# A change to a kernel

A Trainium2 kernel in Tile. Each change is traced through the code before it is run; then its result is given, and at the end why.

## The inputs

From the reference program:

~~~python
D_MODEL = 1024
BATCH = 1
SEQ = 256
DEPTH = 4
CHUNK = 64
Q_BLOCK = 128
N_MIXERS = 3
MLA_HEADS = 16
QK_NOPE = 64
QK_ROPE = 32
V_HEAD = 64
Q_LORA = 384
KV_LORA = 256
ROPE_THETA = 10000.0
CONV_WIDTH = 31
POOL_WINDOWS = (2, 4, 8, 16)
POOL_GROUPS = len(POOL_WINDOWS)
D_FF = 4 * D_MODEL
NORM_EPS = 1e-6
NEG_INF = -1e30
kernel_name = "hybrid_mla_conformer_pool_trunk"
_first_inputs = setup_inputs
_narrow_inputs = setup_inputs
~~~

The reference program's inputs, by name, type and shape:

~~~text
x: float32 [1, 256, 1024]
c: float32 [1, 1024]
positions: int32 [1, 256]
ada_w: float32 [4, 1024, 6144]
ada_b: float32 [4, 6144]
norm_g: float32 [4, 4, 1024]
mla_w_dq: float32 [2, 1024, 384]
mla_q_norm_g: float32 [2, 384]
mla_w_uq: float32 [2, 384, 1536]
mla_w_dkv: float32 [2, 1024, 288]
mla_kv_norm_g: float32 [2, 256]
mla_w_ukv: float32 [2, 256, 2048]
mla_w_o: float32 [2, 1024, 1024]
conv_w_pw1: float32 [1, 1024, 2048]
conv_b_pw1: float32 [1, 2048]
conv_w_dw: float32 [1, 31, 1024]
conv_b_dw: float32 [1, 1024]
conv_ln_g: float32 [1, 1024]
conv_ln_b: float32 [1, 1024]
conv_w_pw2: float32 [1, 1024, 1024]
conv_b_pw2: float32 [1, 1024]
pool_w: float32 [1, 4, 256, 256]
pool_b: float32 [1, 4, 256]
pool_scale: float32 [1, 1024]
ffn_w1: float32 [4, 1024, 4096]
ffn_w2: float32 [4, 4096, 1024]
~~~

## The kernel

This version passes the check below. Parts that the changes do not touch are left out, as marked.

~~~python
import math
from contextlib import ExitStack
import numpy as np
import concourse.bass as bass
import concourse.tile as tile
from concourse import mybir
from concourse.masks import make_identity
from concourse._compat import with_exitstack
F32 = mybir.dt.float32
F32R = mybir.dt.float32r
I32 = mybir.dt.int32
BF16 = mybir.dt.bfloat16
AF = mybir.ActivationFunctionType
ALU = mybir.AluOpType
AX = mybir.AxisListType
PSUM = bass.MemoryType.PSUM
P = 128
D = 1024
S = 256
NT = S // P
KT = D // P
DEPTH = 4
HEADS = 16
NOPE = 64
ROPE = 32
VH = 64
QL = 384
KVL = 256
QKD = NOPE + ROPE
CHUNK = 64
CW = 31
EPS = 1e-6
NEG = -1e30
HG = 4
NG = HEADS // HG
NFC = 16
SCALE = 1.0 / math.sqrt(QKD)
NRAW = 5
NADA = 4
NHL = 6
MV = (2, 4, 6)
LATE = 1
GFREE = 2
CF = 14
@with_exitstack
def tile_trunk(ctx: ExitStack, tc: tile.TileContext, x, cT, pos, invf, ada_w, ada_bg,
# ... lines 47 to 50 left out
    V = nc.vector
    A = nc.scalar
    G = nc.gpsimd
    T = nc.tensor
    cp = ctx.enter_context(tc.tile_pool(name="cp", bufs=1))
    raws = ctx.enter_context(tc.tile_pool(name="raws", bufs=NRAW))
    araws = ctx.enter_context(tc.tile_pool(name="araws", bufs=NADA))
    his = ctx.enter_context(tc.tile_pool(name="his", bufs=NHL))
    los = ctx.enter_context(tc.tile_pool(name="los", bufs=NHL))
    act = ctx.enter_context(tc.tile_pool(name="act", bufs=1))
    tmp = ctx.enter_context(tc.tile_pool(name="tmp", bufs=2))
    sm = ctx.enter_context(tc.tile_pool(name="sm", bufs=4))
    ps = ctx.enter_context(tc.tile_pool(name="ps", bufs=1, space=PSUM))
    dr = ctx.enter_context(tc.tile_pool(name="dr", bufs=3, space=bass.MemoryType.DRAM))
    def bank(tag, name):
        return ps.tile([P, 512], F32, tag=tag, name=name, bufs={"y": 4, "h": 3, "ada": 1}[tag])
    ctx.enter_context(tc.manual_schedule(engines={mybir.EngineType.SP}))
    ct_in = cp.tile([P, KT], F32, name="ct_in")
    nc.sync.dma_start(ct_in, cT)
    cp.tile([P, 16], F32, name="align_c")
    xs = cp.tile([P, NT, D], F32, name="xs")
    pos_sb = cp.tile([P, NT], I32, name="pos_sb")
    bg = cp.tile([P, 2, 512], F32, name="bg")
    G.memset(bg, 0.0)
    ident = cp.tile([P, P], F32, name="ident")
    make_identity(nc, ident)
    mhalf = cp.tile([P, 1], F32, name="mhalf")
    G.memset(mhalf, -0.5)
    ones_c = cp.tile([P, 32], F32, name="ones_c")
    G.memset(ones_c, 1.0)
    ones_f = cp.tile([P, P], F32, name="ones_f")
    G.memset(ones_f, 1.0)
    pick = cp.tile([40, 8], F32R, name="pick")
# ... lines 84 to 86 left out
    sh_cols = cp.tile([P, 40], F32, name="sh_cols")
    G.memset(sh_cols, 0.0)
    ones_r = cp.tile([1, P], F32R, name="ones_r")
    V.tensor_copy(ones_r, ones_f[0:1])
    c_act = cp.tile([P, KT, 32], F32, name="c_act")
    A.activation(c_act, ct_in.unsqueeze(2).to_broadcast([P, KT, 32]), AF.Silu)
    sm.tile([P, 40], F32, tag="align_s", name="align_s", bufs=1)
    HALF = (slice(0, 512), slice(512, 1024))
    def rsqrt_eps(*ms, eng=None):
        v = sm.tile([P, 1], F32, tag="v", name="v")
        if len(ms) == 1:
            G.tensor_scalar(v, ms[0], EPS, None, ALU.add)
        elif eng is V:
            line("dve", V.tensor_scalar(v, ms[0], ms[1], EPS, ALU.add, ALU.add))
        else:
            G.tensor_scalar(v, ms[0], ms[1], EPS, ALU.add, ALU.add)
        r = sm.tile([P, 1], F32, tag="r", name="r")
        gate["pow"] = G.tensor_tensor(r, v, mhalf, op=ALU.pow)
        return r
    last = {}
    def line(eng, ins):
        if eng in last:
            nosync(ins, last[eng])
        last[eng] = ins
        return ins
    def sq(src, n, acc):
        junk = tmp.tile([P, 512], BF16, tag="junk", name="junk", bufs=1)
        return A.activation(junk[:, :src.shape[-1]], src, AF.Square, scale=1.0 / math.sqrt(n),
                            accum_out=acc)
    gate = {"act": None, "dve": None, "pool": None, "pe": None, "free": 0}
    def nosync(ins, behind):
        tc.add_manual_dep(ins.ins, behind.ins.name,
                          mybir.DependencyInfo(mybir.DependencyClass.NoSync,
                                               mybir.DependencyReason.DATA),
                          reason="after the chain")
    def after(ins, eng):
        if gate[eng] is not None and -12 < gate["free"] <= 0:
            nosync(ins, gate[eng])
    fetched = {}
    def fetch(src):
        raw = raws.tile([P, D], F32, tag="raw", name="raw")[0:src.shape[0], 0:src.shape[1]]
        nc.sync.dma_start(raw, src)
        fetched[(src.tensor.name, src.offset)] = raw
    loaded = {}
    def load(src, pre=None, lined=False):
        key = (src.tensor.name, src.offset)
        if key in loaded:
            return loaded.pop(key)
        o = (slice(0, src.shape[0]), slice(0, src.shape[1]))
        if key not in fetched:
            fetch(src)
        raw = fetched.pop(key)
        if pre is not None:
            pre(raw)
        h = his.tile([P, D], F32R, tag="hi", name="hi")[o]
        l = los.tile([P, D], F32R, tag="lo", name="lo")[o]
        put = (lambda ins, eng: line(eng, ins)) if lined else after
        put(A.copy(h, raw), "act")
        put(V.tensor_tensor(l, raw, h.bitcast(F32), op=ALU.subtract), "dve")
        gate["free"] -= 1
        return h, l
# ... lines 148 to 150 left out
    units = []
    scope = [None]
    grp = {}
    def ada_fetch(n):
        for _ in range(n):
            if nfetched[0] == len(todo):
                return
            i, g, k = todo[nfetched[0]]
            nfetched[0] += 1
            raw = araws.tile([P, 2048], F32, tag="araw", name="araw")
            nc.sync.dma_start(raw, ada_w[i, g, k])
            units.append((i, g, k, raw))
            if k == 5:
                nc.sync.dma_start(bg[0:P:32], ada_bg[i, g])
    ALL = range(KT)
    def ada(n, vec=()):
        for _ in range(n):
            if not units:
                ada_fetch(1)
            if not units:
                return
            i, g, k, raw = units.pop(0)
            if k == 0:
                grp.clear()
            if k in vec:
                ck = c_act[:, k, 0:1]
                first = "acc" not in grp
                if first:
                    grp["acc"] = sum_tiles()
                for h, acc in enumerate(grp["acc"]):
                    sl = slice(D * h, D * h + D)
                    if first:
                        V.tensor_scalar(acc, raw[:, sl], ck, None, ALU.mult)
                    else:
                        V.scalar_tensor_tensor(acc, raw[:, sl], ck, acc,
                                               op0=ALU.mult, op1=ALU.add)
            else:
                ada_mm(c_act[:, k, :], [raw[:, D * h:D * h + D] for h in range(2)],
                       k == KT - 1 and "acc" not in grp)
            if k == KT - 1:
                ada_flush(True)
                row = act.tile([P, 512], F32, tag=f"row{g}", name=f"row{g}",
                               bufs=2 if g == 1 else 1)
                V.tensor_tensor(row, grp["pt"], bg[:, 0], op=ALU.add)
                if g == 1:
                    V.tensor_tensor(row, row, bg[:, 1], op=ALU.mult)
                else:
                    V.scalar_tensor_tensor(row[64:], row[64:], 1.0, bg[64:, 1],
                                           op0=ALU.add, op1=ALU.mult)
                rows[(i, g)] = row
    def sum_tiles():
        if scope[0] is None:
            return [tmp.tile([P, D], F32, tag="xa", name="acc") for _ in range(2)]
        t = scope[0].tile([P, 2 * D], F32, tag="acc", name="acc", bufs=1)
        return [t[:, 0:D], t[:, D:]]
    def ada_flush(stop=False):
        if "acc" in grp:
            ada_mm(ones_c, grp.pop("acc"), stop)
    def ada_mm(lhsT, raw, stop):
        first = "pt" not in grp
        if first:
            grp["pt"] = bank("ada", "adap")
        for j in range(4):
            mm = T.matmul(grp["pt"][32 * j:32 * j + 32, :], lhsT, raw[j // 2][:, HALF[j % 2]],
                          start=first, stop=stop)
            if gate["pe"] is not None:
                nosync(mm, gate["pe"])
        gate["ada"] = mm
    def first_unit(q, u, pt):
        raw = araws.tile([P, 2048], F32, tag="araw", name="araw")
        nc.sync.dma_start(raw, ada_w[0, 0, 2 * q + u])
        for k in range(4):
            T.matmul(pt[32 * k:32 * k + 32, :], c_act[:, 4 * u + k, :],
                     raw[:, 512 * k:512 * k + 512], start=(u == 0), stop=(u == 1))
    def first_cols(q, pt):
        row = tmp.tile([P, 512], F32, tag="v", name="row", bufs=3)
        V.tensor_copy(row, pt)
        b = bank("h", "cols")
        for n in range(4):
            gate["pe"] = T.matmul(b[:, n:n + 1], row[:, n * P:(n + 1) * P], sel,
                                  start=(n == 0), stop=(n == 3), skip_group_check=True)
        c4 = sm.tile([P, 4], F32, tag="c4", name="c4", bufs=2)
        V.tensor_tensor(c4, b[:, 0:4], bias4[:, q], op=ALU.add)
        V.tensor_tensor(c4[:, 2:4], c4[:, 2:4], gain4[:, q], op=ALU.mult)
        return c4
    bias4 = cp.tile([P, 4, 4], F32, name="bias4")
    gain4 = cp.tile([P, 4, 2], F32, name="gain4")
    sel = cp.tile([P, 1], F32, name="sel")
    def first_bias():
        V.tensor_reduce(sel, ident[:, 0:P:32], axis=AX.X, op=ALU.add)
        b = bank("h", "bgc")
        for a in range(2):
            for k in range(4):
                T.matmul(b[:, 16 * a + 4 * k:16 * a + 4 * k + 4], bg[:, a, k * P:(k + 1) * P],
                         ident[:, 0:P:32], start=(a == 0 and k == 0), stop=True,
                         skip_group_check=True)
        src = b[:, 0:32].rearrange("p (a g k t j) -> p a t j g k", a=2, g=2, k=2, t=2, j=2)
        dst = bias4.rearrange("p (j g) (t k) -> p t j g k", j=2, t=2)
        V.tensor_copy(dst[:, 0], src[:, 0, 0])
        V.tensor_scalar(dst[:, 1], src[:, 0, 1], 1.0, None, ALU.add)
        V.tensor_copy(gain4.rearrange("p (j g) k -> p j g k", j=2), src[:, 1, 1])
    bct = {}
    def spread(t, row, j):
        d = dr.tile([2, 512], F32, tag="row", name="rowd")
        ins = nc.gpsimd.dma_start(d, row[64 * j:64 * j + 64:32])
        if gate["pool"] is not None:
            nosync(ins, gate["pool"])
        nc.gpsimd.dma_start(t, d.rearrange("a n -> (a n)").unsqueeze(0).to_broadcast([P, D]))
    def bcast(tag, row, j):
        t = act.tile([P, D], F32, tag=f"bc_{tag}", name=f"bc_{tag}")
        spread(t, row, j)
        bct[tag] = t
    def prep(row):
        bcast("a", row, 1)
        bct["sh"] = row
    def shift_rows():
        row = bct["sh"]
        b = bank("h", "sh_ps")
        for k in range(4):
            T.matmul(b[:, 2 * k:2 * k + 2], row[:, k * P:(k + 1) * P], ident[:, 0:33:32],
                     start=(k == 0), stop=(k == 3), skip_group_check=True)
        for a in (0, 32):
            A.copy(sh_cols[:, a:a + 8].rearrange("p (j k) -> p j k", j=2),
                   b[:, 0:8].rearrange("p (k j) -> p j k", j=2))
        b2 = bank("h", "shT_ps")
        T.transpose(b2[0:40, 0:P], sh_cols, ident)
        st = act.tile([40, P], F32R, tag="shT", name="shT")
        shc = act.tile([P, 64], F32, tag="shc", name="shc", bufs=2)[:, 0:KT]
        A.copy(shc.rearrange("p (j k) -> p j k", j=2),
               b[:, 0:8].rearrange("p (k j) -> p j k", j=2))
        bct["shc"] = shc
        A.copy(st, b2[0:40, 0:P])
        V.tensor_tensor(st[32:40], b2[32:40, 0:P], st[32:40].bitcast(F32), op=ALU.subtract)
        bct["shT"] = st
    def cols(ms):
        return [ms[:, n:n + 1] for n in range(ms.shape[-1])]
    def squares(t):
        ms = sm.tile([P, 2], F32, tag="ms", name="ms")
        for n, sl in enumerate(HALF):
            line("act", sq(xs[:, t, sl], D, ms[:, n:n + 1]))
        return ms
    def scaled(t):
        xa = tmp.tile([P, D], F32, tag="xa", name="xa")
        for h in range(2):
            sl = slice(512 * h, 512 * h + 512)
            line("dve", V.tensor_tensor(xa[:, sl], xs[:, t, sl], bct["a"][:, sl], op=ALU.mult))
        return xa
    def shifts(h, tag):
        b = bank(tag, "hT_ps")
        T.matmul(b, bct["shT"], pick[:, 4 * h:4 * h + 4].unsqueeze(2).to_broadcast([40, 4, P]),
                 start=True, stop=False, skip_group_check=True)
        return b
    def transposed0(xa, r):
        dg = tmp.tile([P, P], F32, tag="dg", name="dg")
        line("act", A.activation(dg, ident, AF.Copy, scale=r))
        bs = []
        for h in range(2):
            b = shifts(h, "h")
            for k in range(4):
                kk = 4 * h + k
                T.matmul(b[:, k * P:(k + 1) * P], xa[:, kk * P:(kk + 1) * P], dg,
                         start=False, stop=True, skip_group_check=True)
            bs.append(b.rearrange("p (k t) -> p k t", k=4))
        return bs
    def transposed1(r, hi, lo):
        xa = tmp.tile([P, D], F32, tag="xa", name="xa")
        bks = []
        for ks in ((0, 1), (2, 3), (4, 5, 6, 7)):
            sl = slice(ks[0] * P, (ks[-1] + 1) * P)
            line("dve", V.scalar_tensor_tensor(xa[:, sl], xs[:, 1, sl], r, bct["a"][:, sl],
                                               op0=ALU.mult, op1=ALU.mult))
            for k in ks:
                if k in (0, 1, 2, 4):
                    b = bank("y", "hT_ps")
                    bks.append([])
                bk = b[:, (k % 4) * P:(k % 4 + 1) * P]
                gate["pe"] = T.transpose(bk, xa[:, k * P:(k + 1) * P], ident)
                bks[-1].append((bk, (slice(None), k, slice(P, S)), bct["shc"][:, k:k + 1]))
        for n, part in enumerate(bks):
            for bk, o, sh in part:
                gate["act"] = line("act", A.activation(hi[o], bk, AF.Identity, bias=sh))
            for bk, o, sh in part:
                gate["dve"] = line("dve", V.scalar_tensor_tensor(
                    lo[o], bk, sh, hi[o].bitcast(F32), op0=ALU.add, op1=ALU.subtract))
            if n == LATE:
                yield
    def planes():
        return [act.tile([P, KT, S], F32R, tag=f"hT_{p}", name=f"hT_{p}") for p in ("hi", "lo")]
    def start(hi, lo):
        def sums(t):
            ms = sm.tile([P, 2], F32, tag="ms", name="ms")
            for n in range(2):
                sq(xs[:, t, 512 * n:512 * n + 512], D, ms[:, n:n + 1])
            return rsqrt_eps(*cols(ms))
        def transposes(t):
            for kk in range(KT):
                line("pe", T.transpose(bs[kk // 2][:, (kk % 2) * S + t * P:(kk % 2) * S + t * P + P],
                                       xs[:, t, kk * P:(kk + 1) * P], ident))
        def root(t, r):
            dg = tmp.tile([P, P], F32, tag="dg", name="dg")
            A.activation(dg, ident, AF.Copy, scale=r)
            line("pe", T.matmul(rb[:, t * P:(t + 1) * P], ones_f, dg, start=(t == 0), stop=True,
                                skip_group_check=True))
        def down_weights(k):
            for src, w in ((w_dkv, KVL + ROPE), (w_dq, QL)):
                fetch(src[0].rearrange("p k n -> p (k n)")[:, w * k:w * (k + 2)])
        nc.sync.dma_start(xs[:, 0], x[0])
        nc.sync.dma_start(bg[0:P:32], ada_bg[0, 0])
        nc.sync.dma_start(xs[:, 1], x[1])
        bs = [bank("y", f"xT{q}") for q in range(4)]
        rs = []
        for t in range(NT):
            rs.append(sums(t))
            transposes(t)
        rb = bank("h", "rb")
        for t in range(NT):
            root(t, rs[t])
        rbs = tmp.tile([P, 512], F32, tag="v", name="rbs", bufs=3)
        A.copy(rbs[:, 0:S], rb[:, 0:S])
        first_bias()
        xnT = [tmp.tile([P, D], F32, tag="xa", name="xnT") for _ in range(2)]
        xnT = [xnT[q // 2][:, 512 * (q % 2):512 * (q % 2) + 512] for q in range(4)]
        for q in range(4):
            V.tensor_tensor(xnT[q].rearrange("p (k t) -> p k t", k=2),
                            bs[q].rearrange("p (k t) -> p k t", k=2),
                            rbs[:, 0:S].unsqueeze(1).to_broadcast([P, 2, S]), op=ALU.mult)
        gate["cols"] = []
        for q in range(4):
            pt = bank("ada" if q % 2 == 0 else "h", "adaf")
            first_unit(q, 0, pt)
            if q > 0:
# ... lines 382 to 385 left out
            c4 = first_cols(q, pt)
            gate["cols"].append(gate["pe"])
            v = tmp.tile([P, 512], F32, tag="v", name="hv", bufs=3)
            for k in range(2):
                kk = 2 * q + k
                sl = slice(S * k, S * k + S)
                line("act", A.activation(hi[:, kk], xnT[q][:, sl], AF.Identity,
                                         scale=c4[:, 2 + k:3 + k], bias=c4[:, k:k + 1]))
                line("dve", V.tensor_scalar(v[:, sl], xnT[q][:, sl], c4[:, 2 + k:3 + k],
                                            c4[:, k:k + 1], ALU.mult, ALU.add))
            for k in range(2):
                kk = 2 * q + k
                sl = slice(S * k, S * k + S)
                line("dve", V.tensor_tensor(lo[:, kk], v[:, sl], hi[:, kk].bitcast(F32),
                                            op=ALU.subtract))
        last.clear()
        ada_fetch(2)
        rope_tables()
        gate.update(act=None, dve=None)
    def small_loads():
        nc.sync.dma_start(qgs, q_g.rearrange("j p k -> p j k"))
        nc.sync.dma_start(kgs, kv_g.rearrange("j p k -> p j k"))
        for nm, src in (("b1", b_pw1), ("bd", b_dw), ("lg", ln_g), ("lb", ln_b)):
            nc.sync.dma_start(vecs[nm], src[0])
        nc.sync.dma_start(wd, w_dw[0])
    def y_squares(t, ys, n, ms):
        line("act", sq(ys[t][n], D, ms[:, n:n + 1]))
    def y_scaled(t, ys, h):
        v = tmp.tile([P, 512], F32, tag="v", name="v", bufs=3)
        line("dve", V.tensor_tensor(v, ys[t][h], bct["g"][:, HALF[h]], op=ALU.mult))
        return HALF[h], v
    def residual(t, vs, r):
        for sl, v in vs:
            line("dve", V.scalar_tensor_tensor(xs[:, t, sl], v, r, xs[:, t, sl],
                                               op0=ALU.mult, op1=ALU.add))
    def boundary(ys, units, planes=None, tokens=None):
        ada(units)
        last.clear()
        final = planes is None and tokens is None
        m0, m1 = [sm.tile([P, 2], F32, tag="msy", name="msy") for _ in range(NT)]
        y_squares(0, ys, 0, m0)
        y_squares(0, ys, 1, m0)
        v0 = [y_scaled(0, ys, h) for h in range(2)]
        residual(0, v0, rsqrt_eps(*cols(m0)))
        if final:
            nc.sync.dma_start(out[0], xs[:, 0])
        else:
            ms = squares(0)
            xa = scaled(0)
        y_squares(1, ys, 0, m1)
        if not final:
            r = rsqrt_eps(*cols(ms))
            if tokens is not None:
                tokens(xa, r)
            else:
                bs = transposed0(xa, r)
        v1 = [y_scaled(1, ys, 0)]
        y_squares(1, ys, 1, m1)
        r1 = rsqrt_eps(*cols(m1), eng=V)
        v1.append(y_scaled(1, ys, 1))
        if final:
            for v in v1:
                residual(1, [v], r1)
                nc.sync.dma_start(out[1, :, v[0]], xs[:, 1, v[0]])
            return
        residual(1, v1, r1)
        def fill0(h):
            o = (slice(None), slice(4 * h, 4 * h + 4), slice(0, P))
            line("act", A.copy(planes[0][o], bs[h]))
            line("dve", V.tensor_tensor(planes[1][o], bs[h], planes[0][o].bitcast(F32),
                                        op=ALU.subtract))
        if tokens is None:
            fill0(0)
        ms = squares(1)
        r = rsqrt_eps(*cols(ms), eng=V)
        if tokens is not None:
            tokens(scaled(1), r)
        else:
            rest = transposed1(r, *planes)
            next(rest)
            fill0(1)
            for _ in rest:
                pass
        gate["pool"] = gate["pow"]
        gate["free"] = GFREE
    def mm3(o, ah, al, bh, bl, start, stop, behind=None):
        mm = T.matmul(o, ah, bh, start=start, stop=False, skip_group_check=True)
        if behind is not None:
            nosync(mm, behind)
        T.matmul(o, ah, bl, start=False, stop=False, skip_group_check=True)
        return T.matmul(o, al, bh, start=False, stop=stop, skip_group_check=True)
    def colblock(src, hh, hl, name):
        parts = [load(src[p]) for p in range(2)]
        b = bank("h", name)
        for p, (wh, wl) in enumerate(parts):
            for k in range(4):
                kk = 4 * p + k
                for f in range(2):
                    s = slice(k * 256 + f * P, k * 256 + f * P + P)
                    mm3(b[:, 256 * f:256 * f + 256], wh[:, s], wl[:, s], hh[:, kk], hl[:, kk],
                        start=(kk == 0 and f == 0), stop=(kk == KT - 1))
        return b
    def rowblock(srcs, lh, ll, y, first, last, tiles_first=False):
        parts = [s_ if isinstance(s_, tuple) else load(s_) for s_ in srcs]
        ks = range(len(parts))
        if last:
            order = [(k, t, ns) for t in range(NT) for ns in HALF for k in ks]
        elif tiles_first:
            order = [(k, t, ns) for t in range(NT) for k in ks for ns in HALF]
        else:
            order = [(k, t, ns) for k in ks for t in range(NT) for ns in HALF]
        for k, t, ns in order:
            wh, wl = parts[k]
            ts = slice(t * P, (t + 1) * P)
            n = ns.start // 512
            mm = mm3(y[t][n][:, ns.start - 512 * n:ns.stop - 512 * n], lh[k][:, ts], ll[k][:, ts],
                     wh[:, ns], wl[:, ns], start=(first and k == 0), stop=(last and k == ks[-1]))
            if last:
                gate["pe"] = mm
    def y_banks():
        return [[bank("y", f"y{t}{n}") for n in range(2)] for t in range(NT)]
    def ffn(i, h, units, ahead, mid):
        hh, hl = h
        bcast("g", rows[(i, 1)], 1)
        y = None
        with tc.tile_pool(name=f"ffn{i}", bufs=3) as fp:
            scope[0] = fp
            pend = []
            for c in range(NFC):
                hb = colblock(w1[i, c], hh, hl, "h1")
                r = fp.tile([P, 512], F32, tag="r", name="r", bufs=2)
                A.activation(r, hb, AF.Relu)
                gh = fp.tile([P, 512], F32R, tag="gh", name="gh")
                A.activation(gh, r, AF.Square)
                V.tensor_tensor(r, r, r, op=ALU.mult)
                gl = fp.tile([P, 512], F32R, tag="gl", name="gl")
                gli = V.tensor_tensor(gl, r, gh.bitcast(F32), op=ALU.subtract)
                with tc.issue_after(gli.ins):
                    ada(units[c], vec=ALL)
                if c == CF:
                    ada_fetch(ahead)
                if c == NFC - 1:
                    ada_flush()
                    scope[0] = None
                if c == 12:
                    mid()
                pend.append((c, gh, gl))
                if len(pend) == 2 and c < NFC - 1:
                    if y is None:
                        y = y_banks()
                    cc, gh, gl = pend.pop(0)
                    rowblock([w2[i, 2 * cc + k] for k in range(2)], halves(gh), halves(gl), y,
                             cc == 0, False)
            rowblock([w2[i, 2 * cc + k] for cc in (NFC - 2, NFC - 1) for k in range(2)],
                     halves(pend[0][1]) + halves(pend[1][1]),
                     halves(pend[0][2]) + halves(pend[1][2]), y, False, True)
        return y
    def halves(g):
        return [g[:, 0:S], g[:, S:]]
    cs = cp.tile([P, NT, 2, 16], F32, name="cs")
    sn = cp.tile([P, NT, 2, 16], F32, name="sn")
    def rope_tables():
        nc.sync.dma_start(pos_sb, pos)
        fr = cp.tile([P, 16], F32, name="fr")
        nc.sync.dma_start(fr, invf.to_broadcast([P, 16]))
        pf = sm.tile([P, NT], F32, tag="pf", name="pf", bufs=1)
        V.tensor_copy(pf, pos_sb)
        ang = sm.tile([P, NT, 16], F32, tag="ang", name="ang", bufs=1)
# ... lines 554 to 556 left out
        kq = sm.tile([P, NT, 16], F32, tag="kq", name="kq", bufs=1)
        for mult in (2.0 ** 12, 1.0):
            full = 2.0 * math.pi * mult
            V.tensor_scalar(kq, ang, 1.0 / full, magic, ALU.mult, ALU.add)
            V.tensor_scalar(kq, kq, magic, None, ALU.subtract)
            rest = full
            for s in range(5):
                if s < 4:
                    q = 2.0 ** (math.floor(math.log2(rest)) - 6)
                    part = math.floor(rest / q) * q
                else:
                    part = rest
                rest -= part
                V.scalar_tensor_tensor(ang, kq, -part, ang, op0=ALU.mult, op1=ALU.add)
        lim = 3.1415925
        V.tensor_scalar(ang, ang, lim, -lim, ALU.min, ALU.max)
        A.activation(sn[:, :, 0], ang, AF.Sin)
        V.tensor_scalar(sn[:, :, 1], sn[:, :, 0], -1.0, None, ALU.mult)
        V.scalar_tensor_tensor(ang, ang, -1.0, ang, op0=ALU.mult, op1=ALU.max)
        V.tensor_scalar(ang, ang, -1.0, math.pi / 2, ALU.mult, ALU.add)
        A.activation(cs[:, :, 0], ang, AF.Sin)
        V.tensor_copy(cs[:, :, 1], cs[:, :, 0])
    def rope(t, src, dst, nh):
        def bc(tab):
            return tab[:, t].unsqueeze(1).to_broadcast([P, nh, 2, 16])
        X = src.rearrange("p h (a f) -> p h a f", a=2)
        w = nh * ROPE
        pool = sm if nh == 1 else tmp
        ab = pool.tile([P, 2 * w], F32, tag="ra" if nh == 1 else "xa", name="ra", bufs=2)
        a, b = [ab[:, w * n:w * n + w].rearrange("p (h a f) -> p h a f", h=nh, a=2)
                for n in range(2)]
        V.tensor_tensor(a, X, bc(cs), op=ALU.mult)
        V.tensor_tensor(b, X, bc(sn), op=ALU.mult)
        V.tensor_tensor(dst[:, :, 0:16], a[:, :, 0], b[:, :, 1], op=ALU.add)
        V.tensor_tensor(dst[:, :, 16:32], a[:, :, 1], b[:, :, 0], op=ALU.add)
    def mla(i, h, units, ahead):
        j = i // 3
        hh, hl = h
        vec = MV if i == 0 else ()
        with tc.tile_pool(name=f"mla{i}", bufs=1) as mp:
            qg, kg = qgs[:, j], kgs[:, j]
            kT = mp.tile([P, HG, S], F32, name="kT")
            qT = mp.tile([P, HG, S], F32, name="qT")
            ends = mp.tile([P, 2, NT, 128], F32, name="ends")[:, :, :, 0:QKD + 2]
# ... lines 601 to 604 left out
            qr = mp.tile([P, NT, HEADS, ROPE], F32, name="qr")
# ... lines 606 to 618 left out
            def stats(bs, rank):
                ms = sm.tile([P, 2], F32, tag="ms", name="ms")
                for t in range(NT):
                    line("act", sq(bs[t][:, :rank], rank, ms[:, t:t + 1]))
                v = sm.tile([P, 2], F32, tag="v2", name="v2", bufs=2)
                G.tensor_scalar(v, ms, EPS, None, ALU.add)
                r = sm.tile([P, 2], F32, tag="r2", name="r2", bufs=2)
                G.tensor_tensor(r, v, mhalf.to_broadcast([P, 2]), op=ALU.pow)
                return r
            def normed(bs, rank, r, nm, behind=None):
                pbs = [bank("h", f"{nm}T") for _ in range((rank + 255) // 256)]
                for t in range(NT):
                    cn = tmp.tile([P, D], F32, tag="xa", name="cn")
# ... lines 632 to 640 left out
            def gained(pts, gains, nm):
                hi = mp.tile([P, len(pts), S], F32R, name=f"{nm}_hi")
                lo = mp.tile([P, len(pts), S], F32R, name=f"{nm}_lo")
                for k, b in enumerate(pts):
                    line("act", A.activation(hi[:, k], b, AF.Copy, scale=gains[:, k:k + 1]))
                for k, b in enumerate(pts):
                    line("dve", V.scalar_tensor_tensor(lo[:, k], b, gains[:, k:k + 1],
                                                       hi[:, k].bitcast(F32),
                                                       op0=ALU.mult, op1=ALU.subtract))
                return hi, lo
# ... lines 651 to 671 left out
            def up_weights(g):
                fetch(w_ukv[j, g])
                fetch(w_uq[j, g])
            oh = act.tile([P, KT, S], F32R, tag="hT_hi", name="o_hi")
            ol = act.tile([P, KT, S], F32R, tag="hT_lo", name="o_lo")
            def last_rows():
                n = QKD + 2
                b = bank("h", "ends_ps")
                for w in range(2):
                    for t in range(NT):
                        c0 = w * S + t * P
                        T.transpose(b[0:n, c0:c0 + P], ends[:, w, t], ident)
                A.copy(qT[NOPE:n], b[NOPE:n, 0:S].unsqueeze(1).to_broadcast([n - NOPE, HG, S]))
                V.tensor_copy(kT[NOPE:n],
                              b[NOPE:n, S:].unsqueeze(1).to_broadcast([n - NOPE, HG, S]))
            def heads(dst, b):
                b = b.rearrange("p (f t) -> p f t", f=2)
                A.copy(dst[0:NOPE, 0:HG:2], b[0:NOPE])
                V.tensor_copy(dst[0:NOPE, 1:HG:2], b[NOPE:])
            def keys(g):
                v_ = mp.tile([P, NT, HG, VH], F32, tag="v", name="v_sb", bufs=2)
# ... lines 693 to 709 left out
            def query_rope():
                ws = [w_qr0, w_qr1]
                for t in range(NT):
                    b = bank("h", "qr_ps")
                    ts = slice(t * P, (t + 1) * P)
                    for k in range(3):
                        wh, wl = ws[k // 2]
                        c = slice(512 * (k % 2), 512 * (k % 2) + 512)
                        mm3(b, cqh[:, k, ts], cql[:, k, ts], wh[:, c], wl[:, c],
                            start=(k == 0), stop=(k == 2))
                    rope(t, b.rearrange("p (h d) -> p h d", h=HEADS), qr[:, t], HEADS)
# ... lines 721 to 738 left out
            def project(g):
                if g == 1:
                    ada(units[1], vec)
                v_ = keys(g)
                if g == 0:
                    last_rows()
                    query_rope()
                queries(g)
                return kT, qT, v_
            def scores(g, kT, qT, v_, tag="y"):
                n = QKD + 2
                p0 = mp.tile([P, HG, P], F32, tag="p0", name="p0")
                p1 = mp.tile([P, HG, S], F32, tag="p1", name="p1")
                mx = sm.tile([P, NT, HG], F32, tag="mx", name="mx")
                nm = sm.tile([P, NT, HG], F32, tag="nm", name="nm")
                su = sm.tile([P, NT, HG], F32, tag="su", name="su")
                rc = sm.tile([P, NT, HG], F32, tag="rc", name="rc")
# ... lines 756 to 774 left out
            def values(g, p0, p1, v_, tag="y"):
                ptA = mp.tile([P, HG, S], F32, tag="ptA", name="ptA")
                ptB = mp.tile([P, HG, P], F32, tag="p0", name="ptB")
# ... lines 778 to 798 left out
            def out_rows(g):
                rowblock([w_o[j, 2 * g + k] for k in range(2)],
                         [oh[:, 2 * g + k] for k in range(2)],
                         [ol[:, 2 * g + k] for k in range(2)], y, g == 0, False)
# ... lines 803 to 822 left out
    def conv(i, h, units, ahead):
        j = i // 3
        hh, hl = h
        with tc.tile_pool(name=f"conv{i}", bufs=1) as vp:
            scope[0] = vp
            i32 = vp.tile([P, 32], F32, name="i32")
# ... lines 829 to 832 left out
            up = [vp.tile([P, 288], F32, name=f"up{k}") for k in range(3)]
# ... lines 834 to 837 left out
            def taps(m, u4, dg, c0, w):
                b = bank("h", "dw_ps")
                for mm in range(8):
                    for q in range(4):
                        T.matmul(b[32 * q:32 * q + 32, 0:w], dg[:, mm, q, :],
                                 u4[:, q, mm + c0:mm + c0 + w], start=(mm == 0), stop=(mm == 7))
                uc = vp.tile([P, S], F32, tag="uc", name="uc", bufs=2)
                A.activation(uc[:, 0:w], b[:, 0:w], AF.Identity, bias=vecs["bd"][:, m:m + 1])
                for t in range(w // P):
                    T.transpose(ctok[c0 // P + t][m // 4][:, (m % 4) * P:(m % 4) * P + P],
                                uc[:, t * P:(t + 1) * P], ident)
            def diags(m):
                dg = vp.tile([P, 8, 4, 32], F32, tag="dg", name="dg", bufs=2)
                V.tensor_tensor(dg, wd[:, m].rearrange("p (a b) -> p a b", a=8).unsqueeze(3)
                                .to_broadcast([P, 8, 4, 32]),
                                i32.unsqueeze(1).unsqueeze(1).to_broadcast([P, 8, 4, 32]),
                                op=ALU.mult)
                return dg
            def spread_taps(m, ud):
                u4 = vp.tile([P, 4, 264], F32, tag="u4", name="u4", bufs=3)
                for jj in range(4):
                    nc.sync.dma_start(u4[32 * jj:32 * jj + 32],
                                      ud[:, :, 8 * jj:8 * jj + 264].rearrange("b r t -> r b t"))
                return m, u4
# ... lines 862 to 865 left out
            for m in range(KT):
# ... lines 867 to 870 left out
                sg = vp.tile([P, S], F32, tag="sg", name="sg", bufs=2)
# ... lines 872 to 875 left out
                ud = dr.tile([4, 32, 288], F32, tag="ud", name="ud")
# ... lines 877 to 889 left out
            nosync(A.activation(vp.tile([P, 1], F32, name="warm"), vecs["lb"][:, 0:1], AF.Silu),
# ... lines 891 to 897 left out
            sh_ = act.tile([P, KT, S], F32R, tag="hT_hi", name="s_hi")
            sl_ = act.tile([P, KT, S], F32R, tag="hT_lo", name="s_lo")
            un = []
            for t in range(NT):
                st = sm.tile([P, 2, 6], F32, tag="st", name="st")
                for n in range(2):
                    V.bn_stats(st[:, n], ctok[t][n])
                mv = sm.tile([P, 2], F32, tag="mv", name="mv")
                V.bn_aggr(mv, st)
                r = rsqrt_eps(mv[:, 1:2])
                xn = tmp.tile([P, D], F32, tag="xa", name="un")
# ... lines 909 to 916 left out
            for t in range(NT):
# ... lines 918 to 922 left out
                for g in range(2):
# ... lines 924 to 927 left out
                    sv = vp.tile([P, 4, 264], F32, tag="u4", name="sv", bufs=3)
# ... lines 929 to 943 left out
    def pool_consts(pp, j):
        psc = pp.tile([P, D], F32, name="psc")
        nc.sync.dma_start(psc, pool_s[j].to_broadcast([P, D]))
        band = pp.tile([P, 4, NT, P + 16], F32, name="band")
        nc.sync.dma_start(band, pool_band)
        shb = pp.tile([P, D], F32, name="shb")
        spread(shb, bct["sh"], 0)
        return psc, band, shb
    def pool(i, head, consts, units, ahead):
        j = i // 3
        psc, band, shb = consts
        def gains(raw):
            r = raw.rearrange("p (g k d) -> p g k d", g=2, k=2)
            for g in range(2):
                sl = 512 * gains.n + 256 * g
                V.tensor_tensor(r[:, g], r[:, g],
                                psc[:, sl:sl + 256].unsqueeze(1).to_broadcast([P, 2, 256]),
                                op=ALU.mult)
            gains.n += 1
        gains.n = 0
        def gain_row(raw):
            V.tensor_tensor(raw, raw, psc[0:1, :], op=ALU.mult)
# ... lines 966 to 968 left out
        hs = []
        def tokens(xa, r):
            for h in range(2):
                sl = slice(512 * h, 512 * h + 512)
                line("dve", V.scalar_tensor_tensor(xa[:, sl], xa[:, sl], r, shb[:, sl],
                                                   op0=ALU.mult, op1=ALU.add))
            hs.append(xa)
        head(tokens=tokens)
        for k in range(2):
            fetch(w1[i, 0, k])
        ada(units)
        wp = [load(pool_w[j, k], gains) for k in range(2)]
        bh, bl = load(pool_b[j], gain_row)
        prep(rows[(i, 2)])
        shift_rows()
        bcast("g", rows[(i, 1)], 0)
        ph = act.tile([P, KT, S], F32R, tag="hT_hi", name="p_hi")
        pl = act.tile([P, KT, S], F32R, tag="hT_lo", name="p_lo")
        for t in range(NT):
            for h in range(2):
                b = bank("h", "pT_ps")
                for k in range(4):
                    kk = 4 * h + k
                    ks = slice(kk * P, (kk + 1) * P)
                    T.matmul(b[:, k * P:(k + 1) * P], hs[t][:, ks], band[:, kk // 2, t, 0:P],
                             start=(k == 0), stop=(t == 0), skip_group_check=True)
                    if t:
                        T.matmul(b[:, k * P:k * P + 16], hs[0][:, ks],
                                 band[:, kk // 2, 0, P:P + 16], start=False, stop=True,
                                 skip_group_check=True)
                o = (slice(None), slice(4 * h, 4 * h + 4), slice(t * P, (t + 1) * P))
                b = b.rearrange("p (k t) -> p k t", k=4)
                gate["act"] = A.copy(ph[o], b)
                gate["dve"] = V.tensor_tensor(pl[o], b, ph[o].bitcast(F32), op=ALU.subtract)
        gate["free"] = 0
        y = y_banks()
        for t in range(NT):
            ts = slice(t * P, (t + 1) * P)
            for n in range(2):
                ns = slice(512 * n, 512 * n + 512)
                T.matmul(y[t][n], ones_r, bh[:, ns], start=True, stop=False, skip_group_check=True)
                T.matmul(y[t][n], ones_r, bl[:, ns], start=False, stop=False, skip_group_check=True)
            for g in range(4):
                for k in range(2):
                    a, b = wp[g // 2]
                    ws = slice((2 * (g % 2) + k) * 256, (2 * (g % 2) + k) * 256 + 256)
                    kk = 2 * g + k
                    mm3(y[t][g // 2][:, 256 * (g % 2):256 * (g % 2) + 256], ph[:, kk, ts],
                        pl[:, kk, ts], a[:, ws], b[:, ws], start=False, stop=(k == 1))
        return y
    MIX = {
        0: ([2, 4, 2, 3, 3, 2], 0, 1),
        1: ([0, 0, 2, 0, 1, 2, 1, 0, 1], 3, 4),
        2: (1, 3, 3),
        3: ([0, 2, 0, 0, 0, 0], 0, 0),
    }
    FF = {
        0: ([1, 2, 1, 0, 2, 0, 3, 0, 2, 2, 0, 0, 0, 1, 0, 0], 1, 3),
        1: ([1, 1, 0, 1, 2, 2, 1, 2, 2, 2, 1, 0, 0, 1, 0, 0], 4, 3),
        2: ([0, 2, 0, 2, 0, 3, 1, 1, 2, 0, 2, 0, 1, 3, 0, 1], 3, 0),
        3: ([0, 0, 0, 0, 0, 0, 0, 0, 0, 0, 0, 0, 0, 0, 0, 0], 0, 0),
    }
    qgs = cp.tile([P, q_g.shape[0], 3], F32, name="qgs")
    kgs = cp.tile([P, kv_g.shape[0], 2], F32, name="kgs")
    vecs = {nm: cp.tile([P, w], F32, name=f"cv_{nm}")
            for nm, w in (("b1", 16), ("bd", 8), ("lg", 8), ("lb", 8))}
    wd = cp.tile([P, KT, 32], F32, name="wd")
    y = consts = None
    for s in range(nsub + 1):
        i, m = s // 2, s % 2
        sched = (FF if m else MIX).get(i)
        def head(**kw):
            boundary(y, sched[1], **kw)
        if s == nsub:
            boundary(y, 0)
        elif m == 0 and i % 3 == 2:
            y = pool(i, head, consts, sched[0], sched[2])
            pp.close()
        else:
            hi, lo = planes()
            if s == 0:
                start(hi, lo)
                small_loads()
            else:
                head(planes=(hi, lo))
            if m:
                if i % 3 == 1:
                    pp = ExitStack()
                    pool_p = pp.enter_context(tc.tile_pool(name=f"pool{i + 1}", bufs=1))
                def mid():
                    if i + 1 < DEPTH:
                        prep(rows[(i + 1, 0)])
                        if (i + 1) % 3 != 2:
                            shift_rows()
                    if i % 3 == 1:
                        nonlocal consts
                        consts = pool_consts(pool_p, (i + 1) // 3)
                y = ffn(i, (hi, lo), sched[0], sched[2], mid)
            else:
                y = (mla if i % 3 == 0 else conv)(i, (hi, lo), sched[0], sched[2])
def layout(inp):
    def f(a):
        return np.ascontiguousarray(np.asarray(a))
    n = {k: np.asarray(v) for k, v in inp.items()}
# ... lines 1073 to 1079 left out
    o["ada_w"] = f(n["ada_w"].reshape(DEPTH, KT, P, 6, D)[:, :, :, order]
                   .reshape(DEPTH, KT, P, 3, 2 * D).transpose(0, 3, 1, 2, 4))
    first = n["ada_w"][0].reshape(2, 4, P, 6, 4, 256)[:, :, :, [0, 1]]
    o["ada_w"][0, 0] = first.transpose(4, 0, 2, 1, 3, 5).reshape(KT, P, 2 * D)
    b = n["ada_b"].reshape(DEPTH, 6, D)[:, order].reshape(DEPTH, 3, 4, 512)
    g = n["norm_g"].reshape(DEPTH, 4, 2, 512)
# ... lines 1086 to 1130 left out
    o["pool_band"][:, :, 1, :P] = band[:, P:, P:].transpose(1, 0, 2)
    o["w1"] = f(n["ffn_w1"].reshape(DEPTH, 2, 4, P, NFC, 256).transpose(0, 4, 1, 3, 2, 5)
                .reshape(DEPTH, NFC, 2, P, D))
    o["w2"] = f(n["ffn_w2"].reshape(DEPTH, 4 * KT, P, D))
    return o
_OUT = (NT, P, D)
def kernel(**inputs):
# ... lines 1138 to 1143 left out
    for name, a in layout(inputs).items():
        arrays[f"in_{name}_dram"] = a
        args.append(nc.dram_tensor(f"in_{name}_dram", a.shape, _mybir.dt.from_np(a.dtype),
                                   kind="ExternalInput").ap())
    args.append(nc.dram_tensor("out_0_dram", _OUT, _mybir.dt.from_np(np.dtype("float32")),
# ... lines 1149 to 1154 left out
~~~

## The check

Each version is built for the chip and then run in the instruction-level simulator with its race detector on. The run must end, and the outputs must be finite and agree with the reference within bounds. A version can fail by a data race, a semaphore race, a deadlock, NaN or inf, wrong values, a read of memory that it has not written, or a refusal by the build. The simulator fills memory that was never written with NaN and refuses most reads of bytes that still belong to an earlier tile. Tile gives a tile its slot at its first write; tiles of one tag take their slots in the order in which the code first writes them, while other ready work may be reordered; a deadlock over slots is found when the kernel is built. The race detector takes semaphore waits and drains, with what follows from them, as order. Queue order serves between TensorE's matmuls and transposes, except in the row-tile case below; on another engine it does not order a compute instruction's write after an earlier compute instruction's read, whatever the distance. It also counts as data races, when nothing orders them, two engines on one PSUM bank and 32-partition quadrant, reads included; two matmuls from different row tiles of one tiling mode into one bank and quadrant; and two Pool instructions in which different Q7 cores both read or both write the same 16 partitions, the cores being counted from each operand's start partition. A wait on an engine's compute instruction covers its earlier compute instructions. Most reads of SBUF or PSUM bytes last written under another tensor's name are refused, padding included.

## Change 1, to the kernel above

~~~diff
--- before.py
+++ after.py
@@ -289,6 +289,10 @@
         for n, sl in enumerate(HALF):
             line("act", sq(xs[:, t, sl], D, ms[:, n:n + 1]))
         return ms
+    xx = {}
+    def keep_squares(t, ms):
+        xx[t] = sm.tile([P, 1], F32, tag="xx", name="xx", bufs=2)
+        G.tensor_scalar(xx[t], ms[:, 0:1], ms[:, 1:2], EPS, ALU.add, ALU.add)
     def scaled(t):
         xa = tmp.tile([P, D], F32, tag="xa", name="xa")
         for h in range(2):
@@ -312,10 +316,12 @@
                          start=False, stop=True, skip_group_check=True)
             bs.append(b.rearrange("p (k t) -> p k t", k=4))
         return bs
-    def transposed1(r, hi, lo):
+    def transposed1(r, hi, lo, rest):
         xa = tmp.tile([P, D], F32, tag="xa", name="xa")
         bks = []
         for ks in ((0, 1), (2, 3), (4, 5, 6, 7)):
+            if ks[0] == 4:
+                rest()
             sl = slice(ks[0] * P, (ks[-1] + 1) * P)
             line("dve", V.scalar_tensor_tensor(xa[:, sl], xs[:, 1, sl], r, bct["a"][:, sl],
                                                op0=ALU.mult, op1=ALU.mult))
@@ -341,6 +347,8 @@
             ms = sm.tile([P, 2], F32, tag="ms", name="ms")
             for n in range(2):
                 sq(xs[:, t, 512 * n:512 * n + 512], D, ms[:, n:n + 1])
+            if t == 1:
+                keep_squares(t, ms)
             return rsqrt_eps(*cols(ms))
         def transposes(t):
             for kk in range(KT):
@@ -418,56 +426,89 @@
         for sl, v in vs:
             line("dve", V.scalar_tensor_tensor(xs[:, t, sl], v, r, xs[:, t, sl],
                                                op0=ALU.mult, op1=ALU.add))
-    def boundary(ys, units, planes=None, tokens=None):
+    def cross(t, v, n, prev):
+        sl, v = v
+        junk = tmp.tile([P, 512], BF16, tag="junk2", name="junk2", bufs=1)
+        acc = sm.tile([P, 1], F32, tag="xv", name="xv", bufs=4)
+        line("dve", V.tensor_tensor_reduce(out=junk, in0=v, in1=xs[:, t, sl], scale=2.0 / D,
+                                           scalar=prev, op0=ALU.mult, op1=ALU.add, accum_out=acc))
+        return acc
+    def root_ahead(t, r, xv, vv):
+        v2 = sm.tile([P, 1], F32, tag="v2s", name="v2s", bufs=2)
+        line("dve", V.tensor_tensor(v2, vv[:, 0:1], vv[:, 1:2], op=ALU.add))
+        a = sm.tile([P, 1], F32, tag="ra1", name="ra1", bufs=2)
+        line("dve", V.tensor_scalar(a, v2, r, xv, ALU.mult, ALU.add))
+        b = sm.tile([P, 1], F32, tag="rb1", name="rb1", bufs=2)
+        line("dve", V.tensor_scalar(b, a, r, xx[t], ALU.mult, ALU.add))
+        r2 = sm.tile([P, 1], F32, tag="r", name="r")
+        gate["pow"] = G.tensor_tensor(r2, b, mhalf, op=ALU.pow)
+        return r2
+    def boundary(ys, units, planes=None, tokens=None, first=None):
         ada(units)
         last.clear()
         final = planes is None and tokens is None
         m0, m1 = [sm.tile([P, 2], F32, tag="msy", name="msy") for _ in range(NT)]
+        vv = sm.tile([P, 2], F32, tag="vv", name="vv", bufs=2)
         y_squares(0, ys, 0, m0)
         y_squares(0, ys, 1, m0)
         v0 = [y_scaled(0, ys, h) for h in range(2)]
-        residual(0, v0, rsqrt_eps(*cols(m0)))
+        residual(0, v0, rsqrt_eps(*cols(m0), eng=V))
         if final:
             nc.sync.dma_start(out[0], xs[:, 0])
-        else:
-            ms = squares(0)
-            xa = scaled(0)
-        y_squares(1, ys, 0, m1)
-        if not final:
-            r = rsqrt_eps(*cols(ms))
-            if tokens is not None:
-                tokens(xa, r)
-            else:
-                bs = transposed0(xa, r)
-        v1 = [y_scaled(1, ys, 0)]
-        y_squares(1, ys, 1, m1)
-        r1 = rsqrt_eps(*cols(m1), eng=V)
-        v1.append(y_scaled(1, ys, 1))
-        if final:
+            y_squares(1, ys, 0, m1)
+            v1 = [y_scaled(1, ys, 0)]
+            y_squares(1, ys, 1, m1)
+            r1 = rsqrt_eps(*cols(m1), eng=V)
+            v1.append(y_scaled(1, ys, 1))
             for v in v1:
                 residual(1, [v], r1)
                 nc.sync.dma_start(out[1, :, v[0]], xs[:, 1, v[0]])
             return
-        residual(1, v1, r1)
+        ms = squares(0)
+        r = rsqrt_eps(*cols(ms))
+        y_squares(1, ys, 0, m1)
+        v1 = [y_scaled(1, ys, 0)]
+        line("act", sq(v1[0][1], D, vv[:, 0:1]))
+        xa = tmp.tile([P, D], F32, tag="xa", name="xa")
+        for h in range(2):
+            line("dve", V.tensor_tensor(xa[:, HALF[h]], xs[:, 0, HALF[h]], bct["a"][:, HALF[h]],
+                                        op=ALU.mult))
+            if h == 0:
+                xv = cross(1, v1[0], 0, 0.0)
+        if tokens is not None:
+            tokens(xa, r)
+        else:
+            bs = transposed0(xa, r)
+        y_squares(1, ys, 1, m1)
+        v1.append(y_scaled(1, ys, 1))
+        r1 = rsqrt_eps(*cols(m1), eng=V)
+        line("act", sq(v1[1][1], D, vv[:, 1:2]))
+        xv = cross(1, v1[1], 1, xv)
         def fill0(h):
             o = (slice(None), slice(4 * h, 4 * h + 4), slice(0, P))
             line("act", A.copy(planes[0][o], bs[h]))
-            line("dve", V.tensor_tensor(planes[1][o], bs[h], planes[0][o].bitcast(F32),
-                                        op=ALU.subtract))
+            return lambda: line("dve", V.tensor_tensor(
+                planes[1][o], bs[h], planes[0][o].bitcast(F32), op=ALU.subtract))
         if tokens is None:
-            fill0(0)
-        ms = squares(1)
-        r = rsqrt_eps(*cols(ms), eng=V)
+            low = [fill0(h) for h in range(2)]
+        r = root_ahead(1, r1, xv, vv)
+        if tokens is None:
+            low[0]()
+        residual(1, v1[:1], r1)
         if tokens is not None:
+            residual(1, v1[1:], r1)
             tokens(scaled(1), r)
         else:
-            rest = transposed1(r, *planes)
+            rest = transposed1(r, *planes, lambda: residual(1, v1[1:], r1))
             next(rest)
-            fill0(1)
+            low[1]()
+            if first is not None:
+                first(0)
             for _ in rest:
                 pass
+        keep_squares(1, squares(1))
         gate["pool"] = gate["pow"]
-        gate["free"] = GFREE
+        gate["free"] = GFREE if first is None else 0
     def mm3(o, ah, al, bh, bl, start, stop, behind=None):
         mm = T.matmul(o, ah, bh, start=start, stop=False, skip_group_check=True)
         if behind is not None:
@@ -504,22 +545,54 @@
                 gate["pe"] = mm
     def y_banks():
         return [[bank("y", f"y{t}{n}") for n in range(2)] for t in range(NT)]
-    def ffn(i, h, units, ahead, mid):
+    def mlp_head(i, h):
         hh, hl = h
+        parts = [load(w1[i, 0, p]) for p in range(2)]
+        banks = []
+        def tile_of(t):
+            ts = slice(t * P, (t + 1) * P)
+            b = bank("h", "h0")[:, 0:256]
+            banks.append(b)
+            n = 0
+            for low in (False, True):
+                for kk in range(KT):
+                    wh, wl = parts[kk // 4]
+                    c = slice(256 * (kk % 4), 256 * (kk % 4) + 256)
+                    for st, mv in ((hl, wh),) if low else ((hh, wh), (hh, wl)):
+                        T.matmul(b, st[:, kk, ts], mv[:, c], start=(n == 0), stop=(n == 3 * KT - 1),
+                                 skip_group_check=True)
+                        n += 1
+        return tile_of, banks
+    def ffn(i, h, units, ahead, mid, first):
+        hh, hl = h
+        tile_of, banks = first
         bcast("g", rows[(i, 1)], 1)
         y = None
         with tc.tile_pool(name=f"ffn{i}", bufs=3) as fp:
             scope[0] = fp
             pend = []
             for c in range(NFC):
-                hb = colblock(w1[i, c], hh, hl, "h1")
                 r = fp.tile([P, 512], F32, tag="r", name="r", bufs=2)
-                A.activation(r, hb, AF.Relu)
                 gh = fp.tile([P, 512], F32R, tag="gh", name="gh")
-                A.activation(gh, r, AF.Square)
-                V.tensor_tensor(r, r, r, op=ALU.mult)
                 gl = fp.tile([P, 512], F32R, tag="gl", name="gl")
-                gli = V.tensor_tensor(gl, r, gh.bitcast(F32), op=ALU.subtract)
+                if c == 0:
+                    tile_of(1)
+                    g2 = bank("h", "gT")
+                    for t in range(NT):
+                        rt = r[:, 256 * t:256 * t + 256]
+                        A.activation(rt, banks[t], AF.Relu)
+                        V.tensor_tensor(rt, rt, rt, op=ALU.mult)
+                        for f in range(2):
+                            T.transpose(g2[:, 256 * f + P * t:256 * f + P * t + P],
+                                        rt[:, P * f:P * f + P], ident)
+                    A.copy(gh, g2)
+                    gli = V.tensor_tensor(gl, g2, gh.bitcast(F32), op=ALU.subtract)
+                else:
+                    hb = colblock(w1[i, c], hh, hl, "h1")
+                    A.activation(r, hb, AF.Relu)
+                    A.activation(gh, r, AF.Square)
+                    V.tensor_tensor(r, r, r, op=ALU.mult)
+                    gli = V.tensor_tensor(gl, r, gh.bitcast(F32), op=ALU.subtract)
                 with tc.issue_after(gli.ins):
                     ada(units[c], vec=ALL)
                 if c == CF:
@@ -1023,9 +1096,9 @@
         3: ([0, 2, 0, 0, 0, 0], 0, 0),
     }
     FF = {
-        0: ([1, 2, 1, 0, 2, 0, 3, 0, 2, 2, 0, 0, 0, 1, 0, 0], 1, 3),
-        1: ([1, 1, 0, 1, 2, 2, 1, 2, 2, 2, 1, 0, 0, 1, 0, 0], 4, 3),
-        2: ([0, 2, 0, 2, 0, 3, 1, 1, 2, 0, 2, 0, 1, 3, 0, 1], 3, 0),
+        0: ([0, 2, 2, 1, 2, 1, 2, 1, 2, 1, 0, 0, 0, 1, 0, 0], 0, 3),
+        1: ([0, 1, 2, 2, 2, 2, 1, 2, 2, 2, 2, 0, 0, 2, 0, 0], 0, 3),
+        2: ([0, 2, 2, 2, 1, 2, 1, 2, 2, 1, 2, 0, 1, 2, 0, 1], 0, 0),
         3: ([0, 0, 0, 0, 0, 0, 0, 0, 0, 0, 0, 0, 0, 0, 0, 0], 0, 0),
     }
     qgs = cp.tile([P, q_g.shape[0], 3], F32, name="qgs")
@@ -1046,11 +1119,12 @@
             pp.close()
         else:
             hi, lo = planes()
+            first = mlp_head(i, (hi, lo)) if m else None
             if s == 0:
                 start(hi, lo)
                 small_loads()
             else:
-                head(planes=(hi, lo))
+                head(planes=(hi, lo), first=first and first[0])
             if m:
                 if i % 3 == 1:
                     pp = ExitStack()
@@ -1063,7 +1137,7 @@
                     if i % 3 == 1:
                         nonlocal consts
                         consts = pool_consts(pool_p, (i + 1) // 3)
-                y = ffn(i, (hi, lo), sched[0], sched[2], mid)
+                y = ffn(i, (hi, lo), sched[0], sched[2], mid, first)
             else:
                 y = (mla if i % 3 == 0 else conv)(i, (hi, lo), sched[0], sched[2])
 def layout(inp):
~~~

### Trace

1. Hunks in order.
   - `keep_squares`: new `xx` tag (sm, 2 slots), on Pool.
   - `transposed1`: takes a callback `rest`, run before chunks 4 to 7.
   - `sums`: keeps `xx[1]` at the start.
   - `cross`, `root_ahead`: tags `junk2`, `xv`, `v2s`, `ra1`, `rb1`, and `r`.
   - `boundary`: reordered. Tile 1's root is taken before its residual, low planes are deferred, and `first(0)` is called.
   - `mlp_head`: loads `w1[i, 0]`, uses `h` banks of 256 columns, and takes tokens as the stationary operand.
   - `ffn`: c = 0 is built from token tiles plus transposes.
   - `FF`: new unit counts. The main loop passes `first` on.

2. Is the root taken ahead the right number? With x' = x + r·v, mean(x'²)+EPS = mean(x²)+EPS + r·(2/D)Σvx + r²·mean(v²). `keep_squares` gives `ms0 + ms1 + EPS`, since `sq` scales by 1/sqrt(D). `cross` forms Σ v·xs·(2.0/D), chaining `prev` 0.0 then `xv`. `root_ahead` forms `a = v2*r + xv`, then `b = a*r + xx`, then b^-0.5. The algebra agrees, provided `scalar` seeds the reduction, as its name and the chaining indicate.

3. Do the cross sums read x before the residual? `cross(1, v1[0], 0, 0.0)` and `cross(1, v1[1], 1, xv)` are both traced before `residual(1, v1[:1], r1)`. The DVE chain from `line` runs the same way, and Tile tracks the write after read. `vv[:, 0:1]` and `vv[:, 1:2]` are both written by `sq` accumulators before the `v2` add.

4. Who writes `xx[1]` before each read? `start` writes it for s = 1. Every non-final boundary ends with `keep_squares(1, squares(1))`, after both residual halves, on the token branch as well. Two slots suffice: the old value is read in `root_ahead`, and the new one is written later in that boundary. The final boundary returns before any read; its `vv` is never written, so it takes no slot.

5. Operands. `tensor_scalar(a, v2, r, xv, ...)` has two `[P,1]` scalars, both F32, so the same-dtype requirement for paired scalars, in the Trainium skill's "VectorE: DVE Perf Modes", is met. `cross` has two SBUF inputs, both from partition 0, and an F32 accumulator; bf16 is only the discarded output, as in `sq`. Whether the builder accepts a tile as `scalar` of `tensor_tensor_reduce` is not shown in printed lines.

6. Tile 1 ordering. Chunks (0,1) and (2,3) read xs columns 0 to 511, already updated by `residual(1, v1[:1], r1)`. At `ks[0] == 4` the callback updates columns 512 to 1023, then xa for chunks 4 to 7 is formed. Every half is updated once. On the token path both residuals precede `scaled(1)`.

7. Could the `line` chains form a cycle? ACT: y squares, squares(0), y(1,0), v square, dg, y(1,1), v square, two plane copies, transposed1. dg waits for r from Pool, which waits for squares(0), earlier in ACT. The copies wait for PE, which waits for dg and xa. DVE: xa half 0, cross, xa half 1, v1[1], the root input, cross, root lines, `low[0]`, residual, the xa chunks. `low[0]` waits on an ACT copy that needs xa and dg, both traced earlier. Each edge points back in trace order; no cycle appears.

8. Slots of `v` (3): v0 takes two, v1[0] the third, and v1[1] waits for v0[0], released by `residual(0, ...)`, which is ahead in DVE. `xa` has two: tile 0 and transposed1 (or both held in `hs`). `r` has four: roots r(y0), r(x0), r1, r2, all four fitting.

9. `h` banks (3): transposed0 takes two, `h0` for tile 0 the third. `tile_of(1)` needs one back: bs[0] is freed by its copy and `low[0]`. `gT` needs another: bs[1] is freed by its copy and `low[1]()`. Neither release waits on ffn. The first colblock bank, c = 1, then waits for banks[0], freed by its Relu. `y` banks: transposed1 opens four at k = 0, 1, 2, 4, after all of ys have their square and scaling.

10. `first(0)` reads `hh[:, kk, 0:128]` and `hl`. Both copies and `low[0]`, `low[1]` precede it, so all eight kk of token tile 0 exist. `tile_of(1)` comes after the generator is exhausted. Count: the high pass gives 16 matmuls, the low pass 8, total 24 = 3·KT; start at n = 0, stop at n = 23. At kk = 5 the slice is parts[1], columns 256 to 511, matching colblock's k·256 blocks.

11. Layout of c = 0: banks[t] is [token, 256 hidden]. Transposing `rt[:, 128f:128f+128]` into `g2[:, 256f+128t : +128]` gives hidden on partitions and tokens along columns, the form `halves(gh)` needs. Relu then square matches. F32 transposes do not accumulate onto one another, and each writes its own columns, so flag clearing harms nothing. The Trainium skill's "PSUM — Partial Sum Buffer" makes ACT and DVE reads of one bank a collision; g2 is one tile, so Tile serializes `A.copy(gh, g2)` and the subtraction.

12. Weights held: the two `hi`/`lo` pairs of `w1[i,0]` stay through the boundary, two of six slots; no other load is traced until ffn. Their gates point at earlier instructions. For `w1[i, 0]`, `fetch` on SP waits for raw slots whose readers were traced earlier. The final lines of mla and conv that may prefetch are left out.

13. Unit counts. FF0: 14+1 = 15 before, 15+0 after. FF1: 16+4 = 20, then 20. FF2: 18+3 = 21, then 21. With 88 units after group (0,0): 16 by MIX0, 31 after FF0, 41 after MIX1, 61 after FF1, 65 after pool, 86, 88. At `mid` (c = 12): FF0 has 30, needs 24; FF1 has 59 (one fewer than before), needs 48; FF2 has 83, needs 72. Pool needs 64 for `prep` and the `bcast` of "g" together and has 65. The order of `todo` is left out; this is the evident one. Four prefetched units at FF1 fill `araw`'s four slots but drain from c = 1, and the next fetch comes only when `units` is empty.

14. Names: `first` is None for mixers, and `first and first[0]` stays None; pool uses the default. Growth is about 1.5 KiB per partition, small, and the total cannot be formed.

15. Weighing: no fault was found. The riskiest new access is PE reading both low planes in `first(0)`; `low[1]()` immediately before it closes that. Remaining doubt lies with `tensor_tensor_reduce` taking a tile as its seed and with SBUF space. The forecast is a pass.

Verdict before the run: it passes the check (chance of passing: 82 in 100).

### Result

The version passed the check.

## Why change 1 passed

A near version read memory that it had not written, or went out of bounds:

~~~text
RuntimeError: Attempt to read data for sbuf tensor hT_lo_1483 (id: 242) accessed memory that's potentially conflicting with
  - o_lo_614 (line 749, id: 133)
~~~

From that version to this one:

~~~diff
--- before.py
+++ after.py
@@ -500,9 +500,9 @@
             tokens(scaled(1), r)
         else:
-            if first is not None:
-                first(0)
             rest = transposed1(r, *planes, lambda: residual(1, v1[1:], r1))
             next(rest)
             low[1]()
+            if first is not None:
+                first(0)
             for _ in rest:
                 pass
~~~

The place most easily broken is the early matmul pass `first(0)`, moved ahead of the end of `boundary`. It calls `tile_of(0)`, whose second pass (`low` True) reads `hl[:, kk, ts]` for kk 0 to 7, tokens 0 to 127. Since `fill0` now returns a lambda, the subtraction filling `planes[1]` is traced only when called: `low[0]()` fills kk 0 to 3, `low[1]()` kk 4 to 7. In the passing version both calls, and both ACT copies of `planes[0]`, stand before `first(0)`, so Tile has a writer to order each read behind.

The near version called `first(0)` before `low[1]()`. Kk 4 to 7 of tile 0 then had no writer traced before the read. `lo` and `o_lo` share the one slot of tag `hT_lo`, so those bytes were still last written under the earlier name. The message says so: a read of `hT_lo_1483` conflicts with `o_lo_614`. The deciding rule comes from the check: most reads of bytes last written under another tensor's name are refused, this matmul's among them. Tokens 128 to 255, filled inside `transposed1`, are first read by `tile_of(1)` in `ffn`, after the generator is exhausted.

On a chip. No chip run of this version is shown, and a pass in the simulator leaves that open.

The trace in hindsight. The forecast was right. Step 10 decided it: it found both copies and `low[0]`, `low[1]` before `first(0)`, and step 15 named that read and the closing line, whose order the near version had reversed. Recounted: 16 + 8 = 24 matmuls; FF sums 15, 20 and 21; at `mid` 30, 59 and 83 units.

The pass settles the doubts of steps 5, 14 and 15: the builder takes a tile as `scalar` of `tensor_tensor_reduce`, and the space suffices. Step 2 assumed that `scalar` seeds the sum; agreement with the reference supports it. Steps 12 and 13 leaned on left-out lines (possible prefetches in mla and conv, the order of `todo`) and said so.

To carry over. When a consumer is moved earlier and a producer is turned into a deferred call, list which slices each deferred call writes and check that every one the consumer reads is traced before it, above all where the tile shares a tag with an older one.
